# A change to a kernel

A Trainium2 kernel in raw Bass. Each change is traced through the code before it is run; then its result is given, and at the end why.

## The inputs

From the reference program:

~~~python
D_MODEL = 2048
BATCH = 1
SEQ = 256
DEPTH = 2
N_MIXERS = 2
N_SSD_LAYERS = (DEPTH + 1) // 2
N_DSA_LAYERS = DEPTH // 2
DN_ALPHA = (2.0 * DEPTH) ** 0.25
DN_BETA = (8.0 * DEPTH) ** -0.25
LN_EPS = 1e-5
RMS_EPS = 1e-6
SSD_EXPAND = 2
SSD_D_INNER = SSD_EXPAND * D_MODEL
SSD_HEAD_DIM = 64
SSD_N_HEADS = SSD_D_INNER // SSD_HEAD_DIM
SSD_N_GROUPS = 8
SSD_HEADS_PER_GROUP = SSD_N_HEADS // SSD_N_GROUPS
SSD_D_STATE = 128
SSD_D_CONV = 4
SSD_CHUNK = 256
SSD_CONV_DIM = SSD_D_INNER + 2 * SSD_N_GROUPS * SSD_D_STATE
SSD_IN_DIM = SSD_D_INNER + SSD_CONV_DIM + SSD_N_HEADS
SSD_NORM_GROUP = SSD_D_INNER // SSD_N_GROUPS
DSA_N_HEADS = 32
DSA_HEAD_DIM = 128
DSA_WIDTH = DSA_N_HEADS * DSA_HEAD_DIM
DSA_Q_RANK = 512
DSA_KV_RANK = 256
IDX_N_HEADS = 16
IDX_HEAD_DIM = 64
IDX_TOPK = 256
Q_BLOCK = 128
DSA_IN_DIM = DSA_Q_RANK + DSA_KV_RANK + IDX_HEAD_DIM + IDX_N_HEADS + DSA_WIDTH
CHUNK = 128
GMLP_EXPAND = 2
GMLP_WIDTH = GMLP_EXPAND * D_MODEL
GMLP_GROUPS = 16
def setup_inputs(seed=0):
    out = dict(first_inputs(seed))
    for name, value in second_inputs(seed + 1).items():
        if name != "x":
            out[name + "_2"] = value
    return out
def setup_inputs(seed=0):
    import zlib
    import numpy as np
    out = dict(_drawn_inputs(seed))
    spreads = {}
    factors = {'ssd_conv_b': 4.812,
     'ssd_d_skip': 8.0,
     'ssd_norm_g': 6.341,
     'dsa_q_norm_g': 8.0,
     'dsa_kv_norm_g': 8.0,
     'norm_g_2': 3.431,
     'a_v_norm_g_2': 8.0,
     'final_g_2': 2.848}
    for name, (base, spread) in spreads.items():
        noise = np.random.default_rng([zlib.crc32(name.encode()), seed]).standard_normal(out[name].shape)
        drawn = base * np.exp(spread * noise) if base else spread * noise
        out[name] = __import__('jax').numpy.asarray(drawn.astype(out[name].dtype))
    for name, factor in factors.items():
        out[name] = (out[name] * factor).astype(out[name].dtype)
    return out
~~~

## The kernel

This version passes the check below. Parts that the changes do not touch are left out, as marked.

~~~python
import numpy as np
import concourse.bass as bass
from concourse import mybir
F = mybir.dt.float32
R = mybir.dt.float32r
ALU = mybir.AluOpType
ACT = mybir.ActivationFunctionType
AX = mybir.AxisListType
P = 128
T = 256
DM = 2048
NR = 4
UW = 1024
# ... lines 14 to 19 left out
STILL, MOVING = 128, 496
LINES = {"CQ": MOVING, "CK": MOVING, "Wx7": STILL}
# ... lines 22 to 28 stand in the diff
        self.blocks = {}
        ssd_in = A["ssd_w_in"][0]
        self.mat("bc", 0, ssd_in, DM, [(8192, 512, 0)], 512)
# ... lines 32 to 73 left out
        self.order = []
        for u in self.units:
            if u[0] not in self.order:
# ... lines 77 to 83 stand in the diff
        for k in range(0, nt, n):
            m = min(n, nt - k)
            made.append(len(self.units))
            src = [(0, m, width, o, cn, w[k * P:(k + m) * P, c0:c0 + cn].rearrange("(k p) n -> p k n", p=P))
# ... lines 88 to 92 left out
    def pair(self, a, b, n):
        ua, ub = self.blocks[a], self.blocks[b]
        first = ua[0]
# ... lines 96 to 98 left out
        la, lb = len(ua) - n, len(ub) - n
        self.blocks[a] = list(range(first, first + n)) + list(range(first + 2 * n, first + 2 * n + la))
        self.blocks[b] = list(range(first + n, first + 2 * n)) + [first + 2 * n + la + i for i in range(lb)]
    def slots(self):
        first = {b: us[0] for b, us in self.blocks.items()}
        last = {b: us[-1] for b, us in self.blocks.items()}
# ... lines 105 to 126 stand in the diff
def flat(ap):
    return ap.rearrange("p a n -> p (a n)")
def brc(ap, n):
    return ap.unsqueeze(1).to_broadcast([P, n, ap.shape[1]])
def build(nc, A, out):
    at, bank, shapes = {}, {}, {n: a.shape for n, a in A.items()}
# ... lines 133 to 137 left out
def program(nc, A, out, at, bank, counting):
    plan = Plan(A)
    units = plan.units
# ... lines 141 to 144 left out
    unit_done = signal("pe_units_done")
    pe_made = signal("pe_side_done")
    cast_done = signal("act_casts_done")
    act_made = signal("act_side_done")
    rest_done = signal("dve_rests_done")
    dve_made = signal("dve_side_done")
    pool_made = signal("pool_done")
# ... lines 152 to 155 left out
    def up(s, *event):
        s.n += 1
        note(s, event)
        return s.sem, 1
# ... lines 160 to 163 left out
    def here(s, *event):
        note(s, event)
    def on(*event):
        if counting:
            return unit_done.sem, 1
        name, n = at[event]
        return signals[name].sem, n
    top = [16512]
    def place(name, shape, dt=F, off=None, line=None):
        size = 4 * int(np.prod(shape[1:]))
        if off is None:
            off = (top[0] + 63) // 64 * 64 if line is None else top[0] + (line - top[0]) % 512
            top[0] = off + size
        return nc.alloc_sbuf_tensor_at(name, shape, dt, offset=off, align_bytes=4)
# ... lines 178 to 183 left out
    AA = place("AA", [P, 16, 2, T], R, line=MOVING)
    TB = place("TB", [P, 2])
# ... lines 186 to 190 left out
    eps6 = place("eps6", [P, 2])
    RSK = place("RSK", [P, T])
    CC = place("CC", [P, 4])
# ... lines 194 to 196 left out
    YY = place("YY", [P, 32, 2, T], R, line=MOVING)
    y_at = top[0] - 4 * 64 * T
    lead = (STILL - MOVING) % 512
    YS = place("YS", [P, 16, 2, T], R, y_at + lead)
# ... lines 201 to 204 left out
    VS = place("VS", [P, 4, P], F, y_at + 16384)
    s_at = (top[0] + 63) // 64 * 64
# ... lines 207 to 219 left out
        ("CB", [P, 384], F), ("RI", [P, T], F), ("dtT", [P, 2, 64], F), ("csT", [P, 2, 64], F)])
# ... lines 221 to 226 stand in the diff
        ("SC", [P, 384], F), ("MA", [P, 384], F), ("TRL", [P, 384], F), ("PXB", [P, 2, 384], F),
        ("PT", [P, 384], F), ("M8", [P, 2, 8], F), ("MXB", [P, 2, 8], F)])
    RQ = VVB[:, 1, :, 0:T]
    (RES4, V5, U5, Z5, WS, WM, WR, BS, VS5, VR, GB) = region([
# ... lines 231 to 236 stand in the diff
        ("Z7", [P, 4, T], F), ("O7", [P, 4, T], F), ("ZMB", [P, 2, 384], F), ("LSB", [P, 2, 384], F),
        ("SPB", [P, 2, 384], F), ("NM", [P, 384], F), ("Wx7", [P, 2 * UW], R), ("TG", [P, P], F),
# ... lines 239 to 242 left out
    KW = VVB[:, 0, 0, 0:T]
# ... lines 244 to 249 stand in the diff
    cs_d = nc.dram_tensor("cs_scratch", [64, T], F)
    h2_d = nc.dram_tensor("h2_scratch", [2, 4, P, 512], F)
    def pair_of(u):
# ... lines 253 to 258 stand in the diff
        k = 24 if s == "z1" else 28
        return WY[k][:, 0:UW], WY[k][:, UW:2 * UW]
# ... lines 261 to 273 left out
        done = 0
# ... lines 275 to 285 left out
    def vc(name, i):
        a, b = col[name, i]
        return VC[:, a, b:b + 1]
    def g_of(b):
        return flat(G[:, 2 * plan.half[b]:2 * plan.half[b] + 2, :])
    def done(b):
        return on("unit", plan.blocks[b][-1])
    def walk(unit, go):
        active = []
        def start(name, *args, late=0):
            if name in go:
                active.append([late, go[name](*args)])
        def tick():
            for t in list(active):
                if t[0]:
                    t[0] -= 1
                elif next(t[1], "end") == "end":
                    active.remove(t)
        def drain():
            while active:
                tick()
        def run(b, *tasks, to=None, since=0):
            us = plan.blocks[b][since:to]
            for u in us:
                unit(u)
                if u == plan.blocks[b][-1]:
                    for t in tasks:
                        if isinstance(t, dict):
                            start(*t["do"], late=t["late"])
# ... lines 315 to 320 stand in the diff
        tick()
        run(("bc", 0), ("conv_bc", 0))
        run(("dt", 0), ("dt_task",))
# ... lines 324 to 330 left out
        run(("o1", 0), since=14)
        drain()
        start("ln_first", 1)
# ... lines 334 to 347 stand in the diff
        tick()
        run(("ms", 0), ("ev_ms",))
        run(("gate", 0), ("ev_gate", 0))
# ... lines 351 to 361 left out
        drain()
        start("set4")
        tick()
# ... lines 365 to 380 stand in the diff
            run(("z5", j), later(3, "ev_z5", j))
        run(("o3", 0))
        drain()
# ... lines 384 to 418 left out
    def sync_program():
# ... lines 420 to 425 left out
        def fetch(u):
            s = u % NR
            if u >= NR:
                e.wait_ge(*on("rest", u - NR))
            for a0, nk, width, o, cn, src in units[u][3]:
# ... lines 431 to 438 stand in the diff
            x = A["x"][0].rearrange("(t p) n -> p t n", p=P)
            for i, (c, w) in enumerate(((0, 256), (256, 256), (512, 512), (1024, 512), (1536, 512))):
# ... lines 441 to 515 left out
        walk(unit, dict(turn_in=turn_in, dt_task=dt_task, ssd=ssd, ev_ms=ev_ms, mix_w=mix_w, turn_h=turn_h,
                        set8=set8, finish=finish))
    def tensor_program():
        e = nc.tensor
        ring, holder = [0, 1, 2, 3], {}
        def mm(o, l, r, start, stop):
            return e.matmul(o, l, r, start=start, stop=stop, skip_group_check=True)
        def take(*name):
# ... lines 524 to 528 left out
            bank[name] = b
            return b
# ... lines 531 to 543 stand in the diff
                if i == 0:
# ... lines 545 to 547 left out
                for h in range(4):
                    o = G[:, half + h // 2, (h % 2) * T:(h % 2 + 1) * T]
                    for c in range(2):
                        mm(o, wh[:, h, c, :], CK[:, c, 0, :], c == 0 and h % 2 == 0, False)
                        mm(o, wh[:, h, c, :], CK[:, c, 1, :], False, False)
                        last = mm(o, wl[:, h, c, :], CK[:, c, 0, :], False, c == 1)
# ... lines 554 to 567 left out
            X = {"q": CQ, "qi": CQ, "o1": YY, "o2": YY, "o3": YY, "o4": YS}.get(name, AA)
# ... lines 569 to 571 left out
            nk = units[us[-1]][1][-1] + 1
            for j, k in enumerate(kts):
                if name == "bc" and i == 0 and k % 2 == 0:
                    e.wait_ge(*on("xt", k))
                if name in ("q", "qi") and i == 0 and k == 0:
# ... lines 577 to 588 stand in the diff
                        mm(o, xh, wl[:, j, :], False, False)
# ... lines 590 to 601 stand in the diff
            e.wait_ge(*on("ident"))
            for k in range(0, 16, 2):
                b = take("xt", k)
                if k in (0, 2, 4, 8, 12):
                    e.wait_ge(*on("x", (0, 2, 4, 8, 12).index(k)))
                for i in range(2):
                    for t in range(2):
                        last = transpose(M[:, b, (2 * i + t) * P:(2 * i + t + 1) * P],
# ... lines 610 to 631 left out
        def ssd(g):
            XG = XGB[:, g % 2]
# ... lines 634 to 688 left out
        def ln_sums(s, i):
            RES = (RES2, RES4)[s - 1]
            SQ, SU = (SQ2, SU2) if s == 1 else (SQ4, VA[:, 3:5, :])
# ... lines 692 to 694 left out
            if i == 0:
                for q in range(2):
                    b = take("ln", s, q)
                    ring.remove(b)
            b1, b2 = bank["ln", s, 0], bank["ln", s, 1]
            e.wait_ge(*on("ln_sum", s, i))
# ... lines 701 to 713 stand in the diff
            yield from ln_sums(s, i)
        def ones_of(name, i, src, what, last):
            if name not in bank_held:
                b = take(name)
                ring.remove(b)
                bank_held[name] = b
            b = bank_held[name]
            e.wait_ge(*on(*what))
            ones_sum(M[:, b, 0:T], src, i == 0, last).then_inc(*up(pe_made, name + "_m", i))
            if last:
                ring.append(b)
# ... lines 725 to 769 left out
        def attend(j, c):
            QK, VV = QKB[:, j % 2], VVB[:, j % 2]
            PX, PT_ = PXB[:, c, :], PTB[c]
            for h in (c, c + 2):
# ... lines 774 to 792 left out
                mm(M[:, b, P:T], VV[:, 1, h * P:(h + 1) * P], PT_[:, T:384], False, True).then_inc(
                    *up(pe_made, "pv_m3", j, h))
            yield
        def set4():
            here(unit_done, "end3", "unit")
# ... lines 798 to 810 stand in the diff
        def mix_w(j):
# ... lines 812 to 890 left out
        def turn_h():
            for j in range(4):
                for t in range(2):
                    b = take("ht", j, t)
                    for f in range(4):
                        last = transpose(M[:, b, f * P:(f + 1) * P], RES4[:, 4 * j + f, t * P:(t + 1) * P],
                                         ident[:, :])
                    last.then_inc(*up(pe_made, "ht_t", j, t))
                    yield
        def set8():
            here(unit_done, "end7", "unit")
# ... lines 902 to 914 stand in the diff
                if plan.prior[v] is not None:
                    e.wait_ge(*on("unit", plan.prior[v]))
                elif plan.slot[v] in ("y1", "z1"):
                    e.wait_ge(*on("vc_t"))
                elif plan.slot[v] == "y3":
# ... lines 920 to 925 stand in the diff
                e.copy(wh[:, 0:n], RAW[:, v % NR, 0:n]).then_inc(*up(cast_done, "cast", v))
        def head(dst, src, *event):
            return e.copy(dst, src).then_inc(*up(act_made, *event))
        def y_head(j, src, event, Y=YY):
            e.copy(Y[:, 4 * j:4 * j + 4, 0, :], src).then_inc(*up(act_made, *event))
        def turn_in():
# ... lines 932 to 959 left out
        def ssd(g):
            XG = flat(XGB[:, g % 2])
# ... lines 962 to 1005 left out
        def ln_first(s):
# ... lines 1007 to 1010 left out
            e.activation(PV, M[:, bank.get(("pv", s), 0), 0:T], ACT.Copy, scale=1.0 / 512).then_inc(
# ... lines 1012 to 1015 left out
        def ln_square(s, i):
# ... lines 1017 to 1025 stand in the diff
            e.activation(flat(SQ[:, 0:n, :]), flat(RES[:, k0:k0 + n, :]), ACT.Square).then_inc(
                *up(act_made, *(("ln_s", s, i) if n == 4 else ("ln_sq", s, i))))
# ... lines 1028 to 1073 stand in the diff
        def ev_cq():
            yield
            e.wait_ge(*on("g_read", ("cq", 0)))
            e.activation(flat(QKB[:, 0, 1]), flat(QKB[:, 0, 0]), ACT.Square).then_inc(*up(act_made, "cq_s"))
# ... lines 1078 to 1080 left out
            e.activation(RQ[:, 0, :], M[:, bank.get(("cqs",), 0), 0:T], ACT.Sqrt, scale=1.0 / 512,
                         bias=eps6[:, 0:1]).then_inc(*up(act_made, "read", "cqs"))
# ... lines 1083 to 1149 left out
        def gated(j):
            yield
            e.wait_ge(*on("og", j))
            if j == 7:
                e.wait_ge(*on("unit", plan.slot_end["y3"]))
            y_head(j, OT[:, :, :], ("y_h2", j))
            yield
        def set4():
            here(act_made, "end3", "act")
            e.wait_ge(*on("end3", "dve"))
# ... lines 1160 to 1167 stand in the diff
            e.wait_ge(*on("r5_m", 3))
            e.activation(RSK[:, :], M[:, bank.get(("r5",), 0), 0:T], ACT.Sqrt, scale=1.0 / DM,
                         bias=eps6[:, 0:1]).then_inc(*up(act_made, "read", "r5"))
            yield
        def ev_v5(j):
# ... lines 1173 to 1270 left out
        def finish():
# ... lines 1272 to 1275 left out
            for q in range(2):
                o = OUT[:, 1, 1024 * q:1024 * q + 1024]
                if q == 0:
                    e.wait_ge(*on("fg", 4, 1))
# ... lines 1280 to 1294 stand in the diff
                e.tensor_tensor(wl[:, 0:n], RAW[:, v % NR, 0:n], wh[:, 0:n].bitcast(F), ALU.subtract).then_inc(
                    *up(rest_done, "rest", v))
        def rest(dst, src, head):
            return e.tensor_tensor(dst, src, head.bitcast(F), ALU.subtract)
# ... lines 1299 to 1301 left out
        def turn_in():
# ... lines 1303 to 1311 left out
                e.tensor_copy(VC[:, i, 0:n], M[:, bank.get(("vc",), 0), i * P:i * P + n]).then_inc(
                    *up(dve_made, "vc"))
# ... lines 1314 to 1382 left out
        def ssd(g):
            XG = XGB[:, g % 2]
# ... lines 1385 to 1470 left out
            e.tensor_tensor(r, r, brc(PV, 4), ALU.subtract).then_inc(*up(dve_made, "ln_r", s, 0))
# ... lines 1472 to 1474 left out
        def ln_fold(s, i):
            RES = (RES2, RES4)[s - 1]
            SQ, SU = (SQ2, SU2) if s == 1 else (SQ4, VA[:, 3:5, :])
# ... lines 1478 to 1511 left out
        def ln_block(s, i):
# ... lines 1513 to 1517 left out
            e.wait_ge(*on("pre", s, i))
            if i > 0:
                e.wait_ge(*on("ln_m", s, i - 1))
            e.tensor_tensor(r, r, g_of(b)[:, 0:n * T], ALU.add).then_inc(*up(dve_made, "g_read", b))
            here(dve_made, "ln_r", s, i)
# ... lines 1523 to 1577 stand in the diff
            e.wait_ge(*on("end2", "pool"))
            e.wait_ge(*on("end2", "act"))
            yield
        def ev_cq():
            b = ("cq", 0)
            e.wait_ge(*done(b))
            e.tensor_copy(flat(QKB[:, 0, 0]), g_of(b)).then_inc(*up(dve_made, "g_read", b))
# ... lines 1585 to 1611 left out
            e.tensor_copy(KW[0:96, :], g_of(b)[0:96, 512:768]).then_inc(*up(dve_made, "g_read", b))
# ... lines 1613 to 1750 left out
        def set4():
# ... lines 1752 to 1755 left out
            for q, name in enumerate(("lg", "lb")):
                (a0, b0), (a1, b1) = col[name, 16], col["n2", 0]
                e.tensor_tensor(GB[:, q, :], VC[:, a0, b0:b0 + 16], VC[:, a1, b1:b1 + 16], ALU.mult).then_inc(
                    *up(dve_made, "gb"))
            e.wait_ge(*on("gb"))
# ... lines 1761 to 1771 stand in the diff
            e.wait_ge(*on("read", "r5"))
            e.reciprocal(RSK[:, :], RSK[:, :]).then_inc(*up(dve_made, "r5", "recip"))
# ... lines 1774 to 1865 left out
            e.tensor_tensor(r, r, g_of(b)[:, 0:n * T], ALU.add).then_inc(*up(dve_made, "g_read", b))
# ... lines 1867 to 2014 left out
        def finish():
# ... lines 2016 to 2021 left out
            for q in range(2):
                o = OUT[:, 0, 1024 * q:1024 * q + 1024]
                if q == 0:
                    e.wait_ge(*on("fg", 4, 1))
# ... lines 2026 to 2040 stand in the diff
            e.wait_ge(*on(name, "set"))
            for o in ((0,) if t.shape[1] == P else (0, 256)):
                e.affine_select(out=t[:, o:o + P], in_=t[:, o:o + P], compare_op=compare, fill=fill, base=0,
                                pattern=[[pattern, P]], channel_multiplier=mult).then_inc(*up(pool_made, name))
        def turn_in():
# ... lines 2046 to 2051 left out
        def gate_z(g):
# ... lines 2053 to 2060 left out
            e.tensor_tensor(SZ[:, 0:2, :], SZ[:, 0:2, :], SZ[:, 2:4, :], ALU.add).then_inc(
                *up(pool_made, "fold2", g))
            e.wait_ge(*on("fold2", g))
# ... lines 2064 to 2076 stand in the diff
            e.wait_ge(*on("end2", "act"))
# ... lines 2078 to 2099 stand in the diff
            e.wait_ge(*on("end6", "act"))
# ... lines 2101 to 2104 left out
        def ev_o4(j):
# ... lines 2106 to 2109 left out
            for t in range(2):
                o = OUT[:, t, c:c + w]
# ... lines 2112 to 2118 stand in the diff
    scalar_program()
# ... lines 2120 to 2142 left out
~~~

## The check

Each version is built for the chip and then run in the instruction-level simulator with its race detector on. The run must end, and the outputs must be finite and agree with the reference within bounds. A version can fail by a data race, a semaphore race, a deadlock, NaN or inf, wrong values, a read of memory that it has not written, or a refusal by the build. The simulator fills memory that was never written with NaN and refuses most reads of bytes that still belong to an earlier tile. The race detector takes semaphore waits and drains, with what follows from them, as order. Queue order serves between TensorE's matmuls and transposes, except in the row-tile case below; on another engine it does not order a compute instruction's write after an earlier compute instruction's read, whatever the distance. It also counts as data races, when nothing orders them, two engines on one PSUM bank and 32-partition quadrant, reads included; two matmuls from different row tiles of one tiling mode into one bank and quadrant; and two Pool instructions in which different Q7 cores both read or both write the same 16 partitions, the cores being counted from each operand's start partition. A wait on an engine's compute instruction covers its earlier compute instructions. Most reads of SBUF or PSUM bytes last written under another tensor's name are refused, padding included.

## Change 1, to the kernel above

~~~diff
--- before.py
+++ after.py
@@ -22,7 +22,9 @@
 GATES = ((1, 2), (3,), (4,), (5,), (6,), (7,), (), ())
 OUT_COLS = ((0, 4), (4, 4), (8, 4), (12, 2), (14, 1), (15, 1))
 LAST_COLS = ((0, 512), (512, 512), (1024, 512), (1536, 256), (1792, 256))
-CHUNKS = ((0, 1), (1, 1)) + tuple((k, 2) for k in range(2, 16, 2))
+HALF = 128
+PARTS = ((0, 2), (2, 2), (4, 4), (8, 4), (12, 4))
+HALVED = (("o1", 5), ("cq", 0), ("o2", 5), ("v5", 0))
 class Plan:
     def __init__(self, A):
         self.units = []
@@ -77,7 +79,17 @@
                 self.order.append(u[0])
         self.half = {b: i % 2 for i, b in enumerate(self.order)}
         self.before = {b: self.order[i - 2] if i > 1 else None for i, b in enumerate(self.order)}
+        self.steps = []
+        for b in self.order:
+            us = self.blocks[b]
+            n = 4 if b in HALVED else 0
+            self.steps += [(u, h) for h in range(2) for u in us[:n]] + [(u, None) for u in us[n:]]
+        self.steps.sort(key=self.place)
         self.slots()
+    def place(self, step):
+        u, h = step
+        first = self.blocks[self.units[u][0]][0]
+        return (u, 0) if h is None else (first, 1 + h, u)
     def mat(self, name, i, w, K, cols, width):
         n, nt = UW // width, K // P
         made = self.blocks[name, i] = []
@@ -105,22 +117,29 @@
         extra = {"y1": (first["bc", 1], last["z", 7] + 1), "z1": (first["bc", 1], last["z", 6] + 1),
                  "y3": (first["ms", 0], last["gate", 7] + 1), "y5": (first["v5", 0], last["z5", 6] + 1),
                  "x7": (first["k7", 0], last["z7", 3] + 1)}
+        for i in range(4):
+            extra[f"a{i}"] = (self.blocks["o1", 1][14], first["ms", 0])
+        for i in range(3):
+            extra[f"b{i}"] = (first["o2", 1], first["v5", 1])
         free = [(i, None) for i in range(3)]
         self.slot, self.prior, self.turn = {}, {}, {}
         self.slot_end, ready = {}, 0
-        for u in range(len(self.units)):
+        for u, h in self.steps:
             for name, (a, z) in extra.items():
-                if u == a:
+                if u == a and h != 1:
                     free.append((name, None))
-            alive = 3 + sum(a <= u < z for a, z in extra.values())
             free = [x for x in free if x[0] not in extra or u < extra[x[0]][1]]
-            while ready < min(u + alive, len(self.units)) and free:
-                self.slot[ready], self.prior[ready] = free.pop(0)
-                self.turn.setdefault(u, []).append(ready)
+            while ready < len(self.units):
+                fit = [x for x in free if str(x[0])[0] not in "ab" or ready < extra[x[0]][1]]
+                if not fit:
+                    break
+                free.remove(fit[0])
+                self.slot[ready], self.prior[ready] = fit[0]
+                self.turn.setdefault((u, h), []).append(ready)
                 ready += 1
-            s = self.slot[u]
-            free.append((s, u))
-            self.slot_end[s] = u
+            if h != 0:
+                free.append((self.slot[u], u))
+                self.slot_end[self.slot[u]] = u
 class Signal:
     def __init__(self, nc, name):
         self.name, self.sem, self.n = name, nc.alloc_semaphore(name), 0
@@ -221,6 +240,12 @@
     RES2, PV2, SQ2, SU2, MU2, RS2 = region([
         ("RES2", [P, 16, T], F), ("PV2", [P, T], F), ("SQ2", [P, 4, T], F), ("SU2", [P, 2, T], F),
         ("MU2", [P, T], F), ("RS2", [P, T], F)])
+    after = [s_at + 4 * (16 * T + T + 4 * T + 2 * T + T + T)]
+    WA = []
+    for i in range(4):
+        after[0] += (STILL - after[0]) % 512
+        WA.append(place(f"WA{i}", [P, 2 * UW], R, after[0]))
+        after[0] += 8 * UW
     (CK, CQ, QKB, VVB, SG, OT, KI, WT, SC, MA, TRL, PXB, PT, M8, MXB) = region([
         ("CK", [P, 2, 2, T], R), ("CQ", [P, 4, 2, T], R), ("QKB", [P, 2, 2, 4, T], F),
         ("VVB", [P, 2, 2, 512], F), ("SG", [P, 3, 4, T], F), ("OT", [P, 4, T], F), ("KI", [P, T], F), ("WT", [P, 2, 16], F),
@@ -231,6 +256,12 @@
         ("RES4", [P, 16, T], F), ("V5", [P, 2, 4096], F), ("U5", [P, 4, T], F), ("Z5", [P, 4, T], F),
         ("WS5", [P, 2, P], F), ("WM5", [P, 2, P], F), ("WR5", [P, 2, 2, P], F), ("BS5", [P, 2, P], F),
         ("VS5", [P, 2, 8], F), ("VR5", [P, 2], F), ("GB5", [P, 2, 16], F)])
+    after[0] = s_at + 4 * (16 * T + 5 * T)
+    WB = []
+    for i in range(3):
+        after[0] += (STILL - after[0]) % 512
+        WB.append(place(f"WB{i}", [P, 2 * UW], R, after[0]))
+        after[0] += 8 * UW
     (_, SQ6, GH6) = region([("keep6", [P, 16, T], F), ("SQ6", [P, 4, T], F), ("GH6", [P, 4, T], F)])
     (_, Q7, K7, V7, Z7, O7, ZMB, LSB, SPB, NM, W7, TG, HT) = region([
         ("keep7", [P, 16, T], F), ("Q7", [P, 4, T], F), ("K7", [P, 4, T], F), ("V7", [P, 2, 512], F),
@@ -244,6 +275,7 @@
     PTB = (PT, SC)
     OUT = flat(RES4[:, :, :]).rearrange("p (t n) -> p t n", t=2)
     SQ4, GH4 = U5, Z5
+    GHH = flat(Z5[:, :, :]).rearrange("p (a b n) -> p a b n", a=2, b=4)
     VA = V5[:, 0, 0:5 * T].rearrange("p (a n) -> p a n", a=5)
     G = nc.alloc_psum_tensor("G", [P, 4, 512], F)
     M = nc.alloc_psum_tensor("M", [P, 4, 512], F)
@@ -253,6 +285,9 @@
         s = plan.slot[u]
         if s in (0, 1, 2):
             w = (W3M if units[u][0][0] == "o4" else W3)[s]
+            return w[:, 0:UW], w[:, UW:2 * UW]
+        if str(s)[0] in "ab":
+            w = (WA if s[0] == "a" else WB)[int(s[1])]
             return w[:, 0:UW], w[:, UW:2 * UW]
         if s == "x7":
             return W7[:, 0:UW], W7[:, UW:2 * UW]
@@ -315,6 +350,18 @@
                         else:
                             start(*t)
                 tick()
+        def twice(b, *tasks):
+            us = plan.blocks[b]
+            for h in range(2):
+                for u in us[:4]:
+                    unit(u, h)
+                    if u == us[3] and h == 0:
+                        for t in tasks:
+                            start(*t[:-1], late=t[-1])
+                    tick()
+            for u in us[4:]:
+                unit(u)
+                tick()
         def later(n, *do):
             return {"do": do, "late": n}
         start("turn_in")
@@ -334,14 +381,10 @@
         start("ln_prepare", 1)
         tick()
         run(("o1", 1), later(5, "ln_block", 1, 1), since=14)
-        for i in range(2, 6):
+        for i in range(2, 5):
             run(("o1", i), ("ln_block", 1, i))
-        drain()
-        start("ln_end", 1)
-        tick()
-        start("norm_in", 1)
-        tick()
-        run(("cq", 0))
+        twice(("o1", 5), ("ln_close", 1, 0))
+        twice(("cq", 0))
         drain()
         start("set3")
         start("ev_cq")
@@ -365,16 +408,15 @@
         start("ln_first", 2)
         start("ln_prepare", 2)
         tick()
-        for i in range(1, 6):
+        for i in range(1, 5):
             run(("o2", i), ("ln_block", 2, i))
-        drain()
-        start("ln_end", 2)
-        tick()
-        start("norm_in", 2)
-        start("rms4", late=1)
-        tick()
-        for j in range(8):
-            run(("v5", j), later(9 if j == 0 else 1 if j == 1 else 0, "ev_v5", j))
+        twice(("o2", 5), ("ln_close", 2, 0))
+        twice(("v5", 0), ("rms4", 2))
+        run(("v5", 1), to=5)
+        start("ev_v5", 0)
+        run(("v5", 1), later(1, "ev_v5", 1), since=5)
+        for j in range(2, 8):
+            run(("v5", j), ("ev_v5", j))
         for j in range(8):
             start("mix_w", j)
             run(("u5", j), ("ev_u5", j))
@@ -431,8 +473,8 @@
                 dst = RAW[:, s, a0:a0 + nk * width].rearrange("p (k n) -> p k n", k=nk)[:, :, o:o + cn]
                 e.dma_start(dst, src).then_inc(*landed(raw_here[s], "raw", u))
             fetched[0] = u + 1
-        def unit(u):
-            for v in plan.turn.get(u, ()):
+        def unit(u, h=None):
+            for v in plan.turn.get((u, h), ()):
                 while fetched[0] < min(v + NR + 1, len(units)):
                     fetch(fetched[0])
         def turn_in():
@@ -531,13 +573,14 @@
         def transpose(o, i, idn):
             return e.transpose(o, i, idn)
         A_AT = {"bc": "xt", "dt": "xt", "x": "xt", "z": "xt"}
-        def unit(u):
+        def unit(u, part=None):
             b, kts, width, _ = units[u]
             name, i = b
             us = plan.blocks[b]
-            if u == us[0] and plan.before[b]:
+            if u == us[0] and plan.before[b] and part != 1:
                 e.wait_ge(*on("g_read", plan.before[b]))
-            e.wait_ge(*on("rest", u))
+            if part != 1:
+                e.wait_ge(*on("rest", u))
             wh, wl = pair_of(u)
             half = 2 * plan.half[b]
             if name == "k":
@@ -577,12 +620,12 @@
                     e.wait_ge(*on("cq"))
                 if name in ("o1", "o2", "o3", "o4") and i < 2 and k % 4 == 0:
                     e.wait_ge(*on(name + "_in", k // 4))
-                if (name == "cq" or (name, i) in (("v5", 0),)) and k in [c[0] for c in CHUNKS]:
-                    e.wait_ge(*on("at" + ("1" if name == "cq" else "2"), k))
+                if b in (("cq", 0), ("v5", 0)) and k in [c[0] for c in PARTS]:
+                    e.wait_ge(*on("at1" if name == "cq" else "at2", k, 1 if part is None else part))
                 if (name, i) == ("q7", 0) and k in [c[0] for c in OUT_COLS]:
                     e.wait_ge(*on("at3", k))
                 if name in ("v5", "v7", "o4"):
-                    for t in range(2):
+                    for t in range(2) if part is None else (part,):
                         o = G[:, half + t, 0:width]
                         xh, xl = (X[:, k, q, t * P:(t + 1) * P] for q in range(2))
                         mm(o, xh, wh[:, j, :], k == 0, False)
@@ -590,12 +633,16 @@
                         last = mm(o, xl, wh[:, j, :], False, k == nk - 1)
                 else:
                     for f in range(width // P):
-                        o = G[:, half + f // 2, (f % 2) * T:(f % 2 + 1) * T]
+                        a, z = (0, T) if part is None else (HALF * part, HALF * part + HALF)
+                        o = G[:, half + f // 2, (f % 2) * T + a:(f % 2) * T + z]
                         h, l = wh[:, j, f * P:(f + 1) * P], wl[:, j, f * P:(f + 1) * P]
-                        mm(o, h, X[:, k, 0, :], k == 0 and f % 2 == 0, False)
-                        mm(o, h, X[:, k, 1, :], False, False)
-                        last = mm(o, l, X[:, k, 0, :], False, k == nk - 1)
-            last.then_inc(*up(unit_done, "unit", u))
+                        mm(o, h, X[:, k, 0, a:z], k == 0 and f % 2 == 0 and part != 1, False)
+                        mm(o, h, X[:, k, 1, a:z], False, False)
+                        last = mm(o, l, X[:, k, 0, a:z], False, k == nk - 1)
+            if part != 0:
+                last.then_inc(*up(unit_done, "unit", u))
+            elif u == us[3]:
+                last.then_inc(*up(pe_made, "half", b))
         def ones_sum(o, src, first=True, last=True):
             return mm(o, ones[:, :], src, first, last)
         def turn_in():
@@ -701,13 +748,27 @@
             vals = [SU[:, 0, :]] if n == 4 else [RES[:, k0 + f, :] for f in range(n)]
             sqs = [SQ[:, 0, :]] if n == 4 else [SQ[:, f, :] for f in range(n)]
             for f, v in enumerate(vals):
-                ones_sum(M[:, b1, 0:T], v, i == 0 and f == 0, i == 5 and f == n - 1)
+                ones_sum(M[:, b1, 0:T], v, i == 0 and f == 0, False)
             e.wait_ge(*on("ln_sq", s, i))
             for f, v in enumerate(sqs):
-                last = ones_sum(M[:, b2, 0:T], v, i == 0 and f == 0, i == 5 and f == n - 1)
+                last = ones_sum(M[:, b2, 0:T], v, i == 0 and f == 0, False)
             last.then_inc(*up(pe_made, "ln_m", s, i))
-            if i == 5:
-                ring.extend((b1, b2))
+            yield
+        def ln_close(s):
+            RES, SQ = ((RES2, SQ2), (RES4, SQ4))[s - 1]
+            b1, b2 = bank["ln", s, 0], bank["ln", s, 1]
+            for h in range(2):
+                a, z = HALF * h, HALF * h + HALF
+                yield
+                if h == 1:
+                    yield
+                    yield
+                    yield
+                e.wait_ge(*on("ln_r", s, 5, h))
+                ones_sum(M[:, b1, a:z], RES[:, 15, a:z], False, True).then_inc(*up(pe_made, "ln_s1", s, h))
+                e.wait_ge(*on("ln_sq", s, 5, h))
+                ones_sum(M[:, b2, a:z], SQ[:, 0, a:z], False, True).then_inc(*up(pe_made, "ln_m", s, 5, h))
+            ring.extend((b1, b2))
             yield
         def ln_block(s, i):
             yield
@@ -798,13 +859,13 @@
             here(pe_made, "end3", "pe")
             yield
         def rms4():
-            for i, k in enumerate(range(0, 16, 4)):
-                yield
-                yield
-                yield
-                ones_of("r5", i, SQ4[:, 0, :], ("r5_f", i), i == 3)
-            yield
-            yield
+            yield
+            yield
+            for i in range(4):
+                yield
+                SQ = SQ4 if i % 2 == 0 else GH4
+                ones_of("r5", i, SQ[:, 0, :], ("r5_f", i), i == 3)
+                yield
             yield
             turn_scale("r5")
             yield
@@ -902,13 +963,13 @@
             here(pe_made, "end7", "pe")
             yield
         walk(unit, dict(turn_in=turn_in, dt_task=dt_task, ssd=ssd, gate_z=gate_z, ln_first=ln_first,
-                        ln_block=ln_block, set3=set3, ev_cq=ev_cq, ev_ms=ev_ms, index=index, attend=attend,
+                        ln_block=ln_block, ln_close=ln_close, set3=set3, ev_cq=ev_cq, ev_ms=ev_ms, index=index, attend=attend,
                         set4=set4, rms4=rms4, mix_w=mix_w, ev_u5=ev_u5, set6=set6, ev_o3=ev_o3, scale7=scale7,
                         set7=set7, stick=stick, turn_h=turn_h, set8=set8))
     def scalar_program():
         e = nc.scalar
-        def unit(u):
-            for v in plan.turn.get(u, ()):
+        def unit(u, h=None):
+            for v in plan.turn.get((u, h), ()):
                 n = used(v)
                 wh, _ = pair_of(v)
                 e.wait_ge(*on("raw", v))
@@ -920,6 +981,11 @@
                     e.wait_ge(*on("unit", plan.blocks["o1", 5][-1]))
                 elif plan.slot[v] == "y5":
                     e.wait_ge(*on("unit", plan.blocks["o2", 5][-1]))
+                elif str(plan.slot[v])[0] == "a":
+                    e.wait_ge(*on("end1", "dve"))
+                elif str(plan.slot[v])[0] == "b":
+                    e.wait_ge(*on("end3", "dve"))
+                    e.wait_ge(*on("end3", "pe"))
                 elif plan.slot[v] == "x7":
                     e.wait_ge(*on("end6", "dve"))
                     e.wait_ge(*on("end6", "pe"))
@@ -1017,9 +1083,6 @@
             RES = (RES2, RES4)[s - 1]
             SQ = (SQ2, SQ4)[s - 1]
             k0, n = OUT_COLS[i]
-            if i == 5:
-                e.wait_ge(*on("eps"))
-                e.activation(TB[:, :], eps6[:, :], ACT.Sqrt).then_inc(*up(act_made, "tb", s))
             e.wait_ge(*on("ln_r", s, i))
             if i > 0:
                 e.wait_ge(*on("ln_m", s, i - 1))
@@ -1028,46 +1091,69 @@
             yield
         def ln_block(s, i):
             yield from ln_square(s, i)
-        def ln_end(s):
+        def ln_close(s):
+            RES, SQ = ((RES2, SQ2), (RES4, SQ4))[s - 1]
             PV, RS = (PV2[:, :], RS2[:, :]) if s == 1 else (VA[:, 0, :], VA[:, 2, :])
-            b1 = bank.get(("ln", s, 0), 0)
-            e.wait_ge(*on("ln_m", s, 5))
-            e.activation(PV, M[:, b1, 0:T], ACT.Square, scale=1.0 / DM).then_inc(*up(act_made, "ln_mm", s))
-            e.wait_ge(*on("read", "ln", s, 1))
-            e.activation(RS, RS, ACT.Sqrt, bias=eps6[:, 1:2]).then_inc(*up(act_made, "ln_sd", s))
-            yield
-        def norm_in(s):
-            RES = (RES2, RES4)[s - 1]
-            def gain(c):
-                k, n = CHUNKS[c]
-                if c == 0:
-                    return
+            def square(h):
+                a, z = HALF * h, HALF * h + HALF
+                if h == 0:
+                    e.wait_ge(*on("eps"))
+                    e.activation(TB[:, :], eps6[:, :], ACT.Sqrt).then_inc(*up(act_made, "tb", s))
+                    e.wait_ge(*on("ln_m", s, 4))
+                e.wait_ge(*on("ln_r", s, 5, h))
+                e.activation(SQ[:, 0, a:z], RES[:, 15, a:z], ACT.Square).then_inc(*up(act_made, "ln_sq", s, 5, h))
+            def root(h):
+                a, z = HALF * h, HALF * h + HALF
+                e.wait_ge(*on("ln_s1", s, h))
+                if h == 0:
+                    e.wait_ge(*on("pre", s, 5))
+                e.activation(PV[:, a:z], M[:, bank.get(("ln", s, 0), 0), a:z], ACT.Square, scale=1.0 / DM
+                             ).then_inc(*up(act_made, "ln_mm", s, h))
+                e.wait_ge(*on("ln_var", s, h))
+                e.activation(RS[:, a:z], RS[:, a:z], ACT.Sqrt, bias=eps6[:, 1:2]).then_inc(
+                    *up(act_made, "ln_sd", s, h))
+            def part(h, c):
+                a, z = HALF * h, HALF * h + HALF
+                k, n = PARTS[c]
+                e.wait_ge(*on("nrm", s, h, c))
+                if s == 2 and 5 * h + c > 1:
+                    e.wait_ge(*on("at2", *((PARTS[c - 2][0], h) if c > 1 else (PARTS[c + 3][0], 0))))
                 for i in range(n):
                     f = k + i
-                    if i == 0:
-                        e.wait_ge(*on("nrm", s, c))
-                        if s == 2 and c > 1:
-                            e.wait_ge(*on("at2", CHUNKS[c - 2][0]))
                     if s == 1:
-                        e.activation(RES[:, f, :], RES[:, f, :], ACT.Identity, scale=vc("lg", f),
-                                     bias=vc("lb", f)).then_inc(*up(act_made, "gain", s, c))
+                        e.activation(RES[:, f, a:z], RES[:, f, a:z], ACT.Identity, scale=vc("lg", f),
+                                     bias=vc("lb", f)).then_inc(*up(act_made, "gain", s, h, c))
                     else:
-                        e.activation(GH4[:, 2 * (c % 2) + i, :], RES[:, f, :], ACT.Identity,
+                        e.activation(GHH[:, (5 * h + c) % 2, i, :], RES[:, f, a:z], ACT.Identity,
                                      scale=GB[:, 0, f:f + 1], bias=GB[:, 1, f:f + 1]).then_inc(
-                                         *up(act_made, "gain", s, c))
-            def half(c):
-                k, n = CHUNKS[c]
-                src = RES[:, k:k + n, :] if s == 1 else GH4[:, 2 * (c % 2):2 * (c % 2) + n, :]
-                e.wait_ge(*on("gain", s, c))
-                e.copy(AA[:, k:k + n, 0, :], src).then_inc(*up(act_made, "at_h", s, c))
-            half(0)
-            gain(1)
-            half(1)
-            yield
-            for c in range(2, len(CHUNKS)):
-                gain(c)
-                half(c)
-                yield
+                                         *up(act_made, "gain", s, h, c))
+                src = RES[:, k:k + n, a:z] if s == 1 else GHH[:, (5 * h + c) % 2, 0:n, :]
+                e.wait_ge(*on("gain", s, h, c))
+                e.copy(AA[:, k:k + n, 0, a:z], src).then_inc(*up(act_made, "at_h", s, h, c))
+            square(0)
+            yield
+            root(0)
+            yield
+            part(0, 0)
+            part(0, 1)
+            yield
+            part(0, 2)
+            yield
+            square(1)
+            part(0, 3)
+            yield
+            part(0, 4)
+            root(1)
+            yield
+            part(1, 0)
+            part(1, 1)
+            yield
+            part(1, 2)
+            yield
+            part(1, 3)
+            yield
+            part(1, 4)
+            yield
         def set3():
             here(act_made, "end2", "act")
             yield
@@ -1160,8 +1246,17 @@
             e.wait_ge(*on("end3", "pe"))
             yield
         def rms4():
-            for i in range(4):
-                yield
+            for i, k in enumerate(range(0, 16, 4)):
+                SQ = SQ4 if i % 2 == 0 else GH4
+                e.wait_ge(*on("h4", i))
+                if i > 1:
+                    e.wait_ge(*on("r5_m", i - 2))
+                elif i == 0:
+                    e.wait_ge(*on("ln_m", 2, 5, 1))
+                else:
+                    e.wait_ge(*on("at2", 12, 1))
+                e.activation(flat(SQ[:, :, :]), flat(RES4[:, k:k + 4, :]), ACT.Square).then_inc(
+                    *up(act_made, "r5_s", i))
                 yield
                 yield
             yield
@@ -1280,15 +1375,15 @@
                 e.activation(o, o, ACT.Copy, scale=RR[:, 1:2]).then_inc(*up(act_made, "final", q, 1))
             yield
         walk(unit, dict(turn_in=turn_in, conv_bc=conv_bc, dt_task=dt_task, ssd=ssd, gate_z=gate_z,
-                        ln_first=ln_first, ln_block=ln_block, ln_end=ln_end, norm_in=norm_in, set3=set3,
+                        ln_first=ln_first, ln_block=ln_block, ln_close=ln_close, set3=set3,
                         ev_cq=ev_cq, ev_ms=ev_ms, ev_gate=ev_gate, index=index, ev_k=ev_k, attend=attend,
                         gated=gated, set4=set4, rms4=rms4, ev_v5=ev_v5, ev_u5=ev_u5, ev_z5=ev_z5, set6=set6,
                         ev_o3=ev_o3, scale7=scale7, set7=set7, stick=stick, gated7=gated7, ev_z7=ev_z7,
                         set8=set8, finish=finish))
     def vector_program():
         e = nc.vector
-        def unit(u):
-            for v in plan.turn.get(u, ()):
+        def unit(u, h=None):
+            for v in plan.turn.get((u, h), ()):
                 n = used(v)
                 wh, wl = pair_of(v)
                 e.wait_ge(*on("cast", v))
@@ -1523,55 +1618,81 @@
             if n != 4:
                 here(dve_made, "ln_sum", s, i)
             yield from ln_fold(s, i)
-        def ln_end(s):
+        def ln_close(s):
             RES = (RES2, RES4)[s - 1]
             PV, MU, RS = (PV2[:, :], MU2[:, :], RS2[:, :]) if s == 1 else (VA[:, 0, :], VA[:, 1, :], VA[:, 2, :])
             b1, b2 = bank.get(("ln", s, 0), 0), bank.get(("ln", s, 1), 0)
-            e.wait_ge(*on("ln_mm", s))
-            e.scalar_tensor_tensor(out=RS, in0=M[:, b2, 0:T], scalar=1.0 / DM, in1=PV, op0=ALU.mult,
-                                   op1=ALU.subtract).then_inc(*up(dve_made, "read", "ln", s, 1))
-            e.tensor_scalar(MU, M[:, b1, 0:T], 1.0 / DM, None, ALU.mult).then_inc(
-                *up(dve_made, "read", "ln", s, 0))
-            e.wait_ge(*on("read", "ln", s, 0))
-            e.tensor_tensor(RES[:, 0, :], RES[:, 0, :], MU, ALU.subtract).then_inc(*up(dve_made, "less", s, 0))
-            e.wait_ge(*on("ln_sd", s))
-            e.reciprocal(RS, RS).then_inc(*up(dve_made, "ln_rs", s))
-            yield
-        def norm_in(s):
-            RES = (RES2, RES4)[s - 1]
-            RS = RS2[:, :] if s == 1 else VA[:, 2, :]
-            def normal(c):
-                if c >= len(CHUNKS):
-                    return
-                k, n = CHUNKS[c]
-                r = RES[:, k:k + n, :]
-                if c == 0:
-                    e.wait_ge(*on("ln_rs", s))
-                else:
-                    e.wait_ge(*on("less", s, k + n - 1))
-                e.tensor_tensor(r, r, brc(RS, n), ALU.mult).then_inc(*up(dve_made, "nrm", s, c))
-            def gain0():
-                d = RES[:, 0, :] if s == 1 else GH4[:, 0, :]
-                gain, bias = (vc("lg", 0), vc("lb", 0)) if s == 1 else (GB[:, 0, 0:1], GB[:, 1, 0:1])
-                e.wait_ge(*on("nrm", s, 0))
-                e.tensor_scalar(d, RES[:, 0, :], gain, bias, ALU.mult, ALU.add).then_inc(
-                    *up(dve_made, "gain", s, 0))
-            def half(c):
-                k, n = CHUNKS[c]
-                src = RES[:, k:k + n, :] if s == 1 else GH4[:, 2 * (c % 2):2 * (c % 2) + n, :]
-                e.wait_ge(*on("at_h", s, c))
-                rest(AA[:, k:k + n, 1, :], src, AA[:, k:k + n, 0, :]).then_inc(*up(dve_made, f"at{s}", k))
-            normal(0)
-            gain0()
-            normal(1)
-            half(0)
-            normal(2)
-            half(1)
-            yield
-            for c in range(2, len(CHUNKS)):
-                normal(c + 1)
-                half(c)
-                yield
+            b = ("o1" if s == 1 else "o2", 5)
+            def total(h):
+                a, z = HALF * h, HALF * h + HALF
+                e.wait_ge(*(done(b) if h else on("half", b)))
+                if h == 0:
+                    e.wait_ge(*on("pre", s, 5))
+                e.tensor_tensor(RES[:, 15, a:z], RES[:, 15, a:z], g_of(b)[:, a:z], ALU.add).then_inc(
+                    *up(dve_made, "ln_r", s, 5, h))
+                if h == 1:
+                    here(dve_made, "g_read", b)
+            def scale(h):
+                a, z = HALF * h, HALF * h + HALF
+                e.wait_ge(*on("ln_mm", s, h))
+                e.wait_ge(*on("ln_m", s, 5, h))
+                e.scalar_tensor_tensor(out=RS[:, a:z], in0=M[:, b2, a:z], scalar=1.0 / DM, in1=PV[:, a:z],
+                                       op0=ALU.mult, op1=ALU.subtract).then_inc(*up(dve_made, "ln_var", s, h))
+                e.tensor_scalar(MU[:, a:z], M[:, b1, a:z], 1.0 / DM, None, ALU.mult).then_inc(
+                    *up(dve_made, "ln_mu", s, h))
+                if h == 1:
+                    here(dve_made, "read", "ln", s, 0)
+                    here(dve_made, "read", "ln", s, 1)
+                e.wait_ge(*on("ln_mu", s, h))
+                e.tensor_tensor(RES[:, 0:2, a:z], RES[:, 0:2, a:z], brc(MU[:, a:z], 2), ALU.subtract).then_inc(
+                    *up(dve_made, "less", s, h, 0))
+                e.wait_ge(*on("ln_sd", s, h))
+                e.reciprocal(RS[:, a:z], RS[:, a:z]).then_inc(*up(dve_made, "ln_rs", s, h))
+            def normal(h, c):
+                a, z = HALF * h, HALF * h + HALF
+                k, n = PARTS[c]
+                r = RES[:, k:k + n, a:z]
+                e.wait_ge(*on("ln_rs", s, h))
+                e.wait_ge(*on("less", s, h, c))
+                e.tensor_tensor(r, r, brc(RS[:, a:z], n), ALU.mult).then_inc(*up(dve_made, "nrm", s, h, c))
+            def tails(h, c):
+                a, z = HALF * h, HALF * h + HALF
+                k, n = PARTS[c]
+                src = RES[:, k:k + n, a:z] if s == 1 else GHH[:, (5 * h + c) % 2, 0:n, :]
+                e.wait_ge(*on("at_h", s, h, c))
+                rest(AA[:, k:k + n, 1, a:z], src, AA[:, k:k + n, 0, a:z]).then_inc(*up(dve_made, f"at{s}", k, h))
+            def first_three(h):
+                normal(h, 0)
+                normal(h, 1)
+                tails(h, 0)
+                normal(h, 2)
+                tails(h, 1)
+            total(0)
+            yield
+            scale(0)
+            yield
+            first_three(0)
+            yield
+            normal(0, 3)
+            tails(0, 2)
+            yield
+            total(1)
+            normal(0, 4)
+            tails(0, 3)
+            yield
+            tails(0, 4)
+            scale(1)
+            yield
+            first_three(1)
+            yield
+            normal(1, 3)
+            tails(1, 2)
+            yield
+            normal(1, 4)
+            tails(1, 3)
+            yield
+            tails(1, 4)
+            yield
         def set3():
             here(dve_made, "end2", "dve")
             e.wait_ge(*on("end2", "dve"))
@@ -1761,11 +1882,10 @@
             yield
         def rms4():
             for i, k in enumerate(range(0, 16, 4)):
-                e.wait_ge(*on("at2", k + 2))
+                e.wait_ge(*on("at2", max(2, k), 1))
                 for f in range(k, k + 4):
                     e.tensor_scalar(RES4[:, f, :], RES4[:, f, :], vc("lg", 16 + f), vc("lb", 16 + f), ALU.mult,
                                     ALU.add).then_inc(*up(dve_made, "h4", i))
-                yield
                 yield
                 yield
             yield
@@ -2026,15 +2146,14 @@
                 e.tensor_scalar(o, o, RR[:, 0:1], None, ALU.mult).then_inc(*up(dve_made, "final", q, 0))
             yield
         walk(unit, dict(turn_in=turn_in, conv_bc=conv_bc, dt_task=dt_task, ssd=ssd, gate_z=gate_z,
-                        ln_first=ln_first, ln_prepare=ln_prepare, ln_block=ln_block, ln_end=ln_end,
-                        norm_in=norm_in, set3=set3, ev_cq=ev_cq, ev_ms=ev_ms, ev_qi=ev_qi, index=index,
+                        ln_first=ln_first, ln_prepare=ln_prepare, ln_block=ln_block, ln_close=ln_close, set3=set3, ev_cq=ev_cq, ev_ms=ev_ms, ev_qi=ev_qi, index=index,
                         ev_q=ev_q, ev_v=ev_v, attend=attend, gated=gated, set4=set4, rms4=rms4, ev_v5=ev_v5,
                         mix_w=mix_w, ev_u5=ev_u5, ev_z5=ev_z5, set6=set6, ev_o3=ev_o3, scale7=scale7,
                         set7=set7, ev_q7=ev_q7, ev_k7=ev_k7, ev_v7=ev_v7, ev_z7=ev_z7, stick=stick,
                         gated7=gated7, turn_h=turn_h, set8=set8, ev_o4=ev_o4, finish=finish))
     def pool_program():
         e = nc.gpsimd
-        def unit(u):
+        def unit(u, h=None):
             pass
         def triangle(t, value, compare, fill, pattern, mult, name):
             e.memset(t[:, :], value).then_inc(*up(pool_made, name, "set"))
@@ -2064,13 +2183,21 @@
             e.tensor_tensor(SZ[:, 0:1, :], SZ[:, 0:1, :], SZ[:, 1:2, :], ALU.add).then_inc(
                 *up(pool_made, "fold", g))
             yield
-        def ln_end(s):
+        def ln_close(s):
             RES, MU = ((RES2, MU2[:, :]), (RES4, VA[:, 1, :]))[s - 1]
-            e.wait_ge(*on("read", "ln", s, 0))
-            for k in range(1, 16):
-                e.tensor_tensor(RES[:, k, :], RES[:, k, :], MU, ALU.subtract).then_inc(
-                    *up(pool_made, "less", s, k))
-            yield
+            for h in range(2):
+                a, z = HALF * h, HALF * h + HALF
+                yield
+                if h == 1:
+                    yield
+                    yield
+                    yield
+                e.wait_ge(*on("ln_mu", s, h))
+                for c in range(1, 5):
+                    k, n = PARTS[c]
+                    r = RES[:, k:k + n, a:z]
+                    e.tensor_tensor(r, r, brc(MU[:, a:z], n), ALU.subtract).then_inc(
+                        *up(pool_made, "less", s, h, c))
         def set3():
             here(pool_made, "end2", "pool")
             e.wait_ge(*on("end2", "dve"))
@@ -2078,22 +2205,15 @@
             triangle(TRL, 1.0, ALU.is_ge, 0.0, -1, 1, "trl")
             yield
         def rms4():
-            for i, k in enumerate(range(0, 16, 4)):
-                yield
-                e.wait_ge(*on("h4", i))
-                if i == 0:
-                    e.wait_ge(*on("ln_m", 2, 5))
-                else:
-                    e.wait_ge(*on("r5_m", i - 1))
-                e.tensor_tensor(SQ4[:, :, :], RES4[:, k:k + 4, :], RES4[:, k:k + 4, :], ALU.mult).then_inc(
-                    *up(pool_made, "r5_s", i))
+            for i in range(4):
+                SQ = SQ4 if i % 2 == 0 else GH4
+                yield
                 e.wait_ge(*on("r5_s", i))
-                e.tensor_tensor(SQ4[:, 0:2, :], SQ4[:, 0:2, :], SQ4[:, 2:4, :], ALU.add).then_inc(
+                e.tensor_tensor(SQ[:, 0:2, :], SQ[:, 0:2, :], SQ[:, 2:4, :], ALU.add).then_inc(
                     *up(pool_made, "r5_2", i))
                 e.wait_ge(*on("r5_2", i))
-                e.tensor_tensor(SQ4[:, 0:1, :], SQ4[:, 0:1, :], SQ4[:, 1:2, :], ALU.add).then_inc(
+                e.tensor_tensor(SQ[:, 0:1, :], SQ[:, 0:1, :], SQ[:, 1:2, :], ALU.add).then_inc(
                     *up(pool_made, "r5_f", i))
-                yield
                 yield
         def set7():
             e.wait_ge(*on("end6", "dve"))
@@ -2112,7 +2232,7 @@
                 e.wait_ge(*on("sq8", j, t))
                 e.tensor_tensor(o, o, FG[:, c:c + w], ALU.mult).then_inc(*up(pool_made, "fg", j, t))
             yield
-        walk(unit, dict(turn_in=turn_in, gate_z=gate_z, ln_end=ln_end, set3=set3, rms4=rms4, set7=set7,
+        walk(unit, dict(turn_in=turn_in, gate_z=gate_z, ln_close=ln_close, set3=set3, rms4=rms4, set7=set7,
                         ev_o4=ev_o4))
     sync_program()
     tensor_program()
~~~

### Trace

1. The hunks, in order:
   - Plan: `CHUNKS` becomes `HALF`, `PARTS`, `HALVED`. `steps` are (unit, half) pairs. Slots a0..a3 and b0..b2 are added, and turns are keyed by (u, h).
   - SBUF: `WA0..3` are placed after the RES2 region's tensors, `WB0..2` after 21 T-wide rows of the RES4 region. `GHH` is a view of Z5.
   - `pair_of` maps the new slots. `twice` runs four units on one half of the tokens, then on the other.
   - Tensor `unit(u, part)` writes half the columns of a G bank and raises `half`. `ln_close` replaces `ln_end` and `norm_in` and stands on four engines, TensorE now among them, touching, among others, G, the M banks b1, b2, RES, SQ, PV, MU, RS and AA.
   - `rms4` moves its squares from Pool to ScalarE and alternates SQ4 and GH4.
   - Sync, scalar and vector `unit` use the new turn key. Scalar gains waits for the a and b slots.

2. Do the steps sort into the order in which `twice` walks? With first unit f, half 0 has keys (f,1,f)..(f,1,f+3), half 1 has (f,2,f)..(f,2,f+3), and later units have (f+4,0) and up. That is the order of `twice`. Block ("o1",5) has column width 128, so 8 K tiles per unit over 32 tiles gives exactly 4 units. ("cq",0) at width 512 has 8 units, 4 of them halved. The orders agree.

3. Can slots run out while half 0 frees none? Around ("o1",5) there are 3 + 4 = 7 slots and only 4 must stay resident. Around ("o2",5) there are 3 + 3 = 6. `if h != 0` frees a slot only after half 1. `fit` keeps a and b slots from units at or past their end. Casts wait on `plan.prior` units that finished in earlier steps. No shortage arises.

4. Do WB writes meet V5? WB starts at s_at + 4*(16*256 + 5*256) = s_at + 21504 and ends near s_at + 46080 plus at most 1536 of alignment. V5 spans s_at + 16384 to s_at + 49152, and VA ends at 21504. WB therefore lies in V5 past VA, clear of U5 and Z5. WB units all precede ("v5",1), and `ev_v5` 0 starts five units into ("v5",1). Its own body is left out. For WA, `end1` is raised in lines left out, so its coverage of PE and ACT readers is not decided here.

5. Is the has_written state right for half 1? In the non-v5 branch, start is `k == 0 and f % 2 == 0 and part != 1`. For ("o1",5), f is only 0, so unit 0 of half 0 starts and clears the bits of the whole bank. Columns 128..255 then have clear bits, and the first half-1 matmul overwrites them. The Trainium skill's PSUM page states this: first_mm clears the bank and a later matmul without it overwrites where the bit is clear. Values close. For v5, each half has its own bank `half + t`, with its own start.

6. Do the engines' ticks deadlock? Tick 1 follows unit 3 of half 0.
   - Tick 1: DVE `total(0)`, ACT `square(0)`.
   - Tick 2: PE sums of half 0, then ACT `root(0)` with DVE `scale(0)`, which hands over ln_mm, ln_var and ln_sd in turn; Pool subtracts after ln_mu.
   - Tick 5: DVE `total(1)`, which needs half 1's last unit, already issued by PE at that step; ACT `square(1)`.
   - Tick 6: PE sums of half 1, DVE `scale(1)`, ACT `root(1)`.

   PE enters cq half 0 before tick 6 and needs at1(0,0), made at DVE tick 3. Half 1 of cq begins at step 10 and needs at1(0,1), from DVE tick 7. No cycle appears.

7. Do the M banks collide between half-0 readers and half-1 sums? PE's half-1 sums wait on `ln_r, s, 5, 1`, raised by `total(1)` at DVE tick 5, after `scale(0)` read b1 and b2 at tick 2. ACT's read of b1 (`ln_mm` 0) is waited on by that same `scale(0)`. The M reads are ordered before PE writes these banks again.

8. Is G treated the same way? Take ("o1",5), first trip. Half 0 writes `o = G[:, half + f // 2, (f % 2) * T + a:(f % 2) * T + z]` with f = 0, a = 0, z = 128: bank `half`, columns 0..127. After unit 3, `last.then_inc(*up(pe_made, "half", b))`. DVE's `total(0)` then runs `e.wait_ge(*(done(b) if h else on("half", b)))` and reads `g_of(b)[:, 0:128]`. `g_of` flattens G from bank `2 * plan.half[b]`, so this is the same bank `half`, all 128 partitions.

9. What does PE do meanwhile? Its next step is `unit(us[0], 1)`: a = 128, z = 256, bank `half` again, columns 128..255. Is there a wait on DVE's read? `if u == us[0] and plan.before[b] and part != 1` skips the g_read wait, and `if part != 1` skips the rest wait. The `name + "_in"` wait needs i < 2, and here i = 5. PE's `ln_close` only yields at tick 1 and first waits on `ln_r, s, 5, 0` at tick 2, after the whole first half-1 unit, 8 K tiles of three matmuls, is issued. A still-active `ln_block` 4 could wait only on events of block 4, which DVE raises before `total(0)`.

10. So the read of columns 0..127 by VectorE and PE's writes to columns 128..255 of one bank have no order between them. Disjoint columns do not save it. The PSUM page of the Trainium skill counts TensorE write against VectorE read per bank and 32-partition quadrant, at disjoint columns too, and all four quadrants are shared. The check names this pairing a data race. ("o2",5) repeats it with `s == 2`. The halved cq has no reader between its halves, and v5's halves use different banks, so neither adds a case.

11. Remaining places. `rms4`: ACT squares wait on `h4` and on `r5_m` of i - 2, or on `ln_m` and `at2` before the first uses of SQ4 and GH4; Pool folds wait on r5_s, and PE waits on r5_f. That chain closes. GHH's two buffers are rewritten only after at2 of two parts earlier. The new operands are SBUF reads and writes for Pool, which touches no PSUM, and one PSUM input per VectorE instruction.

12. Weighing: slots, accumulation bits and tick order hold on the printed lines, and WA's coverage stays partly unseen. The G bank shared by `total(0)` and half 1 is unordered on every schedule, occurs first at ("o1",5), and raises a bank conflict before any output is compared. The forecast is a data race reported on PSUM tensor G between TensorE and VectorE.

Verdict before the run: it fails with a data race (chance of passing: 5 in 100).

### Result

The version failed with a data race.

~~~text
PsumBankConflict: PSUM bank conflict (core 0): DVE READ(G) and the earlier PE WRITE(G) both use PSUM bank 0, partitions 0-31, and nothing orders them: the earlier instruction is PE instruction #5716 and engine DVE is only synchronized with PE instructions through #5696.
Prior Instruction I-8023 :  PE Matmult out=[dt.float32@G_set+128:[[2048, 128], [1, 128]]] in=[dt.float32r@YY_69_set+3456:[[16384, 128], [1, 128]], dt.float32r@W0_50_set+768:[[2048, 128], [1, 128]]] start_tensor_calc=False stop_tensor_calc=False tile_size=(128, 128) tile_position=(0, 0) 
Current Instruction I-27452 : DVE TensorTensor wait:S[dve_side_done]>=484 out=[dt.float32@RES2_87_set+3840:[[4096, 128], [1, 128]]] in=[dt.float32@RES2_87_set+3840:[[4096, 128], [1, 128]], dt.float32@G_set:[[2048, 128], [1, 128]]] op=AluOpType.add  update:S[dve_side_done]++1
~~~

## Trying a fix

Step 10 found it: DVE I-27452 reads columns 0..127 of G bank 0 after PE matmult I-8023 (#5716) wrote from `G_set+128`; DVE is synchronized through #5696. A repair must separate the halves; the block's idle second bank does so without a wait.

~~~diff
--- before.py
+++ after.py
@@ -635,7 +635,8 @@
                     for f in range(width // P):
                         a, z = (0, T) if part is None else (HALF * part, HALF * part + HALF)
-                        o = G[:, half + f // 2, (f % 2) * T + a:(f % 2) * T + z]
+                        far = 1 if part == 1 and name in ("o1", "o2") else 0
+                        o = G[:, half + f // 2 + far, (f % 2) * T + a:(f % 2) * T + z]
                         h, l = wh[:, j, f * P:(f + 1) * P], wl[:, j, f * P:(f + 1) * P]
-                        mm(o, h, X[:, k, 0, a:z], k == 0 and f % 2 == 0 and part != 1, False)
+                        mm(o, h, X[:, k, 0, a:z], k == 0 and f % 2 == 0 and (part != 1 or far == 1), False)
                         mm(o, h, X[:, k, 1, a:z], False, False)
                         last = mm(o, l, X[:, k, 0, a:z], False, k == nk - 1)
@@ -1629,5 +1630,5 @@
                 if h == 0:
                     e.wait_ge(*on("pre", s, 5))
-                e.tensor_tensor(RES[:, 15, a:z], RES[:, 15, a:z], g_of(b)[:, a:z], ALU.add).then_inc(
+                e.tensor_tensor(RES[:, 15, a:z], RES[:, 15, a:z], g_of(b)[:, 512 * h + a:512 * h + z], ALU.add).then_inc(
                     *up(dve_made, "ln_r", s, 5, h))
                 if h == 1:
~~~

Half 1 of ("o1", 5) and ("o2", 5) now fills the second bank of the block's own pair, which `g_read` of the block two earlier already frees. Its first matmul starts a group of its own, and `total(1)` reads at 512 + 128. No space or count changes. The remaining risk is a second fault in the later halved code or in the WA and WB slots, whose surroundings are partly left out; the printed chains appear closed, so passing is likelier. Chance of passing: 77 in 100.

The patched version failed with a data race.

~~~text
RaceCondition: Single-core race (core 0)
WRITE(TRL_107) without proper synchronization with prior op READ(WA3_96) which is PE instruction #5916, but this WRITE is only synchronized with PE instructions through #5820.
Prior Instruction I-8236 :  PE Matmult out=[dt.float32@G_set+1920:[[2048, 128], [1, 128]]] in=[dt.float32r@AA_56_set+640:[[8192, 128], [1, 128]], dt.float32r@WA3_96_set+1920:[[2048, 128], [1, 128]]] start_tensor_calc=False stop_tensor_calc=False tile_size=(128, 128) tile_position=(0, 0)  update:S[pe_units_done]++1
Current Instruction I-30326 :  PL Memset wait:S[act_side_done]>=127 out=[dt.float32@TRL_107_set:[[384, 128], [1, 384]]] mode=Const constant=1065353216  update:S[pool_done]++1
~~~

### A second try, on top of the first

The run no longer reports G bank 0; that fault is gone and another shows. Pool I-30326, the memset in `triangle(TRL, ...)` of `set3`, is synchronized with PE through #5820, while PE #5916 (I-8236), which ends a unit by raising `pe_units_done`, still reads WA3. The change lends `a` slots to cq units until ms starts and places WA after RES2's tensors, where TRL later lies. Pool's `set3` waits only for `end2` of DVE and ACT, which no longer imply that PE has finished cq. A repair can order Pool's write after the last cq unit. The other engines' `ev_cq` already does so, by `done(b)` and then `g_read`. A wait before `triangle` also covers Pool's later writes. The WB slots end before ("v5", 1), and `ev_v5` likely waits for its block.

~~~diff
--- before.py
+++ after.py
@@ -2204,4 +2204,5 @@
             e.wait_ge(*on("end2", "dve"))
             e.wait_ge(*on("end2", "act"))
+            e.wait_ge(*done(("cq", 0)))
             triangle(TRL, 1.0, ALU.is_ge, 0.0, -1, 1, "trl")
             yield
~~~

The wait counts the last cq unit, and PE's completion there covers every WA reader, #5916 included, because `a` slots end before ms. PE needs nothing of Pool's `set3` to finish cq, and `end2` of Pool is noted before the wait, so no cycle arises. The risk left is a later fault that this one hid, chiefly a reader or writer around the WB slots, V5 and `rms4`, where several bodies are left out. Chance of passing: 73 in 100.

The patched version passed the check.

The run confirms both repairs; the patched version was not run on a chip. They cure the faults and keep the halves. Given up is the freedom of Pool's TRL writes to run beside the last cq matmuls. The second try's "which no longer imply that PE has finished cq" is false: `set3` had the same place and DVE and ACT waits before. Its remark on `ev_v5` was a guess at left-out lines.

## Why change 1 failed

The check, like the Trainium skill's PSUM page, goes by bank and 32-partition quadrant. That page measured error 1004 and wrong reader data for such pairs, so a chip could show both. Before the change the block had no read between halves.

The second rule is that memory lent to weights may be rewritten only after the matmuls that read it. Before, the plan had no slot behind RES2's tensors while cq ran (`x7` opens only at k7), so TRL covered no weights that cq still read.

The trace in hindsight. The forecast was right for the first fault, and steps 8 to 10 decided it. One wording is false: step 9 says of `ln_block` 4 "events of block 4, which DVE raises"; PE also waits on `ln_sq`, which ScalarE raises through `act_made`. The conclusion stands. The repeat at ("o2",5) is covered by the same lines of the patched version, which ran clean.

Step 4 left WA's coverage to unseen lines and asked only about earlier readers of that memory. It did not compare WA3 with what is written there afterwards, though printed sizes suffice. Counted from s_at, TRL starts at 57472, plus at most 512 of alignment, and WA3 ends at 58368 or later, so they overlap. The body of `region` is left out, and the message confirms the overlap. That became the second fault.

To carry over. When a block is split so that one engine reads the first part while TensorE computes the second, check that the parts lie in different PSUM banks or different 32-partition quadrants, or that the second part waits for the read; disjoint columns of one bank and quadrant are not enough. When idle memory is lent as a buffer, check each later writer of it against the last reader of the loan as well as the first writer against earlier readers.
